# A change to a kernel

A Trainium2 kernel in raw Bass. Each change is traced through the code before it is run; then its result is given, and at the end why.

## The inputs

From the reference program:

~~~python
D_MODEL = 1024
BATCH = 1
SEQ = 1024
DEPTH = 2
F32 = jnp.float32
EPS = 1e-6
Q_BLOCK = 128
ROPE_THETA = 500000.0
ROT_FRACTION = 4
SSD_HEADS = 4
SSD_HEAD_DIM = 64
SSD_D_INNER = SSD_HEADS * SSD_HEAD_DIM
SSD_GROUPS = 2
SSD_STATE = 128
SSD_CONV = 4
SSD_CONV_DIM = SSD_D_INNER + 2 * SSD_GROUPS * SSD_STATE
SSD_CHUNK = 128
DSA_HEADS = 4
DSA_HEAD_DIM = 64
IDX_HEADS = 8
IDX_DIM = 64
IDX_TOPK_MAX = 256
MLA_HEADS = 4
MLA_Q_RANK = 256
MLA_KV_RANK = 128
MLA_NOPE = 64
MLA_ROPE = 32
MLA_V = 64
FOX_HEADS = 4
FOX_HEAD_DIM = 64
FOX_FORGET_BIAS_INIT = 2.0
MIX_WIDTH = SSD_D_INNER + DSA_HEADS * DSA_HEAD_DIM + MLA_HEADS * MLA_V + FOX_HEADS * FOX_HEAD_DIM
IN_COLS = sum(IN_SPLITS)
MOE_GROUPS = 4
MOE_EXPERTS_PER_GROUP = 8
MOE_EXPERTS = MOE_GROUPS * MOE_EXPERTS_PER_GROUP
MOE_TOPK = 2
MOE_FF = 256
MOE_BLOCK = 128
kernel_name = 'hybrid_ssd_dsa_mla_fox_hmoe'
~~~

The reference program's inputs, by name, type and shape:

~~~text
x: float32 [1, 1024, 1024]
positions: int32 [1, 1024]
norm_mix: float32 [2, 1024]
w_in: float32 [2, 1024, 3184]
ssd_conv_w: float32 [2, 4, 768]
ssd_conv_b: float32 [2, 768]
ssd_dt_bias: float32 [2, 4]
ssd_a_log: float32 [2, 4]
ssd_d: float32 [2, 4]
ssd_norm: float32 [2, 256]
mla_q_norm: float32 [2, 256]
mla_w_uq: float32 [2, 256, 384]
mla_kv_norm: float32 [2, 128]
mla_w_ukv: float32 [2, 128, 512]
fox_f_bias: float32 [2, 4]
w_out: float32 [2, 1024, 1024]
norm_ffn: float32 [2, 1024]
router_group_w: float32 [2, 1024, 4]
router_group_b: float32 [2, 4]
router_expert_w: float32 [2, 1024, 32]
router_expert_b: float32 [2, 32]
expert_w_gate: float32 [2, 32, 1024, 256]
expert_w_up: float32 [2, 32, 1024, 256]
expert_w_down: float32 [2, 32, 256, 1024]
final_norm: float32 [1024]
~~~

## The kernel

This version passes the check below. Parts that the changes do not touch are left out, as marked.

~~~python
from contextlib import ExitStack
import numpy as np
import concourse.bass as bass
from concourse import mybir
F32 = mybir.dt.float32
I32 = mybir.dt.int32
BF16 = mybir.dt.bfloat16
F16 = mybir.dt.float16
ALU = mybir.AluOpType
ACT = mybir.ActivationFunctionType
AX_X = mybir.AxisListType.X
P = 128
EPS = 1e-6
NEG = -1e30
DEPTH, SEQ, D = 2, 1024, 1024
T = SEQ // P
K = D // P
HALF = 512
NH, HD = 4, 64
CONV, CONV_DIM = 4, 768
CB = CONV_DIM // P
IDX_HEADS = 8
# ... lines 23 to 26 left out
EXPERTS = GROUPS * PER_GROUP
# ... lines 28 to 32 left out
NW = 4
QUADS = EXPERTS // NW
COLS = dict(z=(0, 256), xbc=(256, 1024), dt=(1024, 1028), dsa=(1028, 1412), idxq=(1412, 1924),
            idxk=(1924, 1996), mla=(1996, 2412), foxqk=(2412, 2924), foxv=(2924, 3180), foxf=(3180, 3184))
class Ring:
    def __init__(self):
        self.n = 0
    def next(self):
        self.n += 1
        return self.n - 1
class Chain:
    def __init__(self, eng, sem):
        self.eng, self.sem, self.n = eng, sem, 0
    def go(self, ins):
        self.n += 1
        ins.then_inc(self.sem, 1)
# ... lines 49 to 51 left out
def trunk(nc, x_in, positions, norm_mix, w_in, conv_w, conv_b, dt_bias, a_log, ssd_d, ssd_norm,
# ... lines 53 to 56 left out
    with ctx:
        def sb(name, shape, dt=F32):
            return ctx.enter_context(nc.sbuf_tensor(name, shape, dt))
        X = sb("residual", [P, T, D])
        HT = sb("normed_cols", [P, K, SEQ])
        YT = sb("heads_cols", [P, K, SEQ])
        WR = sb("w_ring", [P, 2, K, HALF])
# ... lines 64 to 68 left out
        before = sb("before", [P, P], BF16)
# ... lines 70 to 91 left out
        bits = sb("bits", [P, 31], I32)
        tok = sb("tok", [P, T])
        def g(off, *shape, dt=F32, parts=P):
            n = int(np.prod(shape))
            v = G[0:parts, off:off + n]
            if dt is not F32:
                v = v.bitcast(dt)
            if len(shape) == 2:
                v = v.rearrange("p (a b) -> p a b", a=shape[0])
            if len(shape) == 3:
                v = v.rearrange("p (a b c) -> p a b c", a=shape[0], b=shape[1])
            return v
        PS = [ctx.enter_context(nc.psum_tensor(f"bank{i}", [P, 2 * HALF], F32)) for i in range(4)]
        def bank(i):
            return PS[i // 2][:, (i % 2) * HALF:(i % 2 + 1) * HALF]
        layer_sems = []
        def sem(name):
            s = ctx.enter_context(nc.semaphore(name))
            layer_sems.append(s)
            return s
# ... lines 112 to 127 left out
        w_loaded = [sem("w_loaded0"), sem("w_loaded1")]
        w_used = sem("w_used")
# ... lines 130 to 135 left out
        proj_ready = sem("proj_ready")
        proj_taken = sem("proj_taken")
        vec_chain = sem("vec_chain")
        act_chain = sem("act_chain")
        pool_chain = sem("pool_chain")
        conv_done = sem("conv_done")
        silu_done = sem("silu_done")
        v2a = sem("vec_to_act")
        a2v = sem("act_to_vec")
# ... lines 145 to 155 stand in the diff
        ssd_scores = sem("ssd_scores")
        ssd_decay = sem("ssd_decay")
# ... lines 158 to 162 left out
        lg_ready = sem("lg_ready")
        lg_taken = sem("lg_taken")
        rel_ready = sem("rel_ready")
        rel_taken = sem("rel_taken")
# ... lines 167 to 213 left out
        def settled(eng, s, value):
            eng.wait_ge(s, value)
            eng.sem_inc(wait_carrier, 1)
# ... lines 217 to 227 left out
        CHUNKS = [
# ... lines 229 to 232 left out
            ([COLS["idxq"]], [("row", "idxq", 0, 512)]),
            ([COLS["mla"], COLS["foxf"]], [("row", "mla", 0, 420)]),
            ([COLS["foxqk"]], [("col", ("foxqk", b), b * P, P) for b in range(4)]),
            ([COLS["foxv"]], [("row", "foxv", 0, 256)]),
        ]
        SSD_CHUNKS, DSA_CHUNKS, LATER_CHUNKS = (0, 1, 2), (3, 4), (5, 6, 7)
# ... lines 239 to 244 stand in the diff
        N_STAGED = 3 * T
        def uses(chunks):
            for c in chunks:
                for use in CHUNKS[c][1]:
                    for part in range(T if use[0] == "row" else 2):
                        yield c, use, part, use == CHUNKS[c][1][-1] and part == (T if use[0] == "row" else 2) - 1
# ... lines 251 to 272 left out
        scores = g(0, 4224)
        vD = g(7744, T, HD)
        qTd = g(8256, 2, SEQ)
        kTd = g(10304, SEQ)
# ... lines 277 to 295 stand in the diff
        off = 0
        for t in range(2, T):
            S_OFF[t] = off
# ... lines 299 to 301 left out
        stage = YT[:, 2:4, :].rearrange("p a (b n) -> p (a b) n", b=2)
# ... lines 303 to 318 left out
        f_rows, f_tmp = (forget[:, i, :].rearrange("p (t h) -> p t h", t=T) for i in range(2))
# ... lines 320 to 325 left out
        KINDS = {
# ... lines 327 to 369 left out
        def _(sp):
# ... lines 371 to 382 left out
            with sp.Fori(0, DEPTH) as l:
                def load_chunk(c):
                    if c >= 2:
                        sp.wait_ge(w_used, c - 1)
                    at = 0
                    spans = CHUNKS[c][0] if c < OUT_CHUNK else [((c - OUT_CHUNK) * HALF, (c - OUT_CHUNK + 1) * HALF)]
                    src = w_in if c < OUT_CHUNK else w_out
# ... lines 390 to 399 left out
                for i, v in enumerate((dt_bias, a_log, f_bias)):
                    sp.dma_start(head_par[:, i, :], v[l, :].unsqueeze(0).to_broadcast([P, NH])).then_inc(params_in, 16)
                sp.dma_start(dskip[:, :], ssd_d[l, :].unsqueeze(0).to_broadcast([P, NH])).then_inc(params_in, 16)
                sp.dma_start(rbias[:, 0:GROUPS], rg_b[l, :].unsqueeze(0).to_broadcast([P, GROUPS])).then_inc(params_in, 16)
                sp.dma_start(rbias[:, GROUPS:], re_b[l, :].unsqueeze(0).to_broadcast([P, EXPERTS])).then_inc(params_in, 16)
                for c in range(1, 7):
                    load_chunk(c)
                first = sum(1 for _ in uses(SSD_CHUNKS + DSA_CHUNKS))
                later = list(uses(LATER_CHUNKS))
                for i, (c, use, part, last_use) in enumerate(later):
                    width, name, hs = use[3] if use[0] == "row" else HALF, use[1], slice(part * HALF, (part + 1) * HALF)
                    sp.wait_ge(proj_taken, first + i + 1)
                    if name == "mla":
                        dst, width = mla_dram[part * P:(part + 1) * P, :], 416
# ... lines 414 to 417 left out
                    sp.dma_start(dst, stage[:, i % 4, 0:width]).then_inc(stage_out[i % 4], 16)
                    if last_use and c + 2 != OUT_CHUNK:
                        load_chunk(c + 2)
                for i in range(4):
# ... lines 422 to 428 stand in the diff
                sp.dma_start(wukv[:, :], w_ukv[l]).then_inc(mla_w, 16)
                sp.wait_ge(fox_fixed, 1)
# ... lines 431 to 437 left out
                for i in range(2):
                    sp.dma_start(fox_v[i].rearrange("p t h d -> p t (h d)"),
                                 fox_v_dram[i * HALF:(i + 1) * HALF, :].rearrange("(t p) n -> p t n", p=P)).then_inc(fox_in, 16)
                reached(sp, PHASE["fox"])
                sp.dma_start(gain[:, :], norm_ffn[l, :].unsqueeze(0).to_broadcast([P, D])).then_inc(gain_in, 16)
# ... lines 443 to 449 left out
                sp.dma_start(gain[:, :], gains_dram[l + 1, :].unsqueeze(0).to_broadcast([P, D])).then_inc(gain_in, 16)
                sp.wait_ge(out_ready, 2 * T)
                def load_gu(e, s):
                    sp.dma_start(Wgu[s][:, 0, :, :], w_gate[l, e].rearrange("(p k) n -> p k n", k=K)).then_inc(gu_in[s], 16)
                    sp.dma_start(Wgu[s][:, 1, :, :], w_up[l, e].rearrange("(p k) n -> p k n", k=K)).then_inc(gu_in[s], 16)
# ... lines 455 to 497 left out
        def _(pool):
# ... lines 499 to 522 left out
            chain(pool.iota(bits[:, :], pattern=[[1, 31]], base=0, channel_multiplier=0))
            pool.sem_inc(setup_done, 1)
# ... lines 525 to 544 stand in the diff
                pool.wait_ge(idx_ready, 1)
                for e in range(EXPERTS):
# ... lines 547 to 577 left out
        def _(pe):
            tr = Ring()
            def turn(pieces, wait=None):
# ... lines 581 to 583 left out
                for col, rows, src in pieces:
                    last = pe.transpose(bank(4 + r % 2)[0:rows, col:col + src.shape[0]], src,
# ... lines 586 to 596 left out
            with pe.Fori(0, DEPTH) as l:
                tr, proj, lg, och = Ring(), Ring(), Ring(), Ring()
# ... lines 599 to 602 left out
                def project(chunks, before=lambda n: None):
                    for c, use, part, last_use in uses(chunks):
                        before(proj.n)
                        n = proj.next()
                        if n >= 4:
                            pe.wait_ge(proj_taken, n - 3)
                        pe.wait_ge(w_loaded[c % 2], 16 * sum(len(CHUNKS[x][0]) for x in range(c % 2, c + 1, 2)))
                        kind, _, at, width = use
                        for k in range(K):
                            w = WR[:, c % 2, k, at:at + width]
                            if kind == "row":
                                m = pe.matmul(proj_bank(n)[:, 0:width], HT[:, k, part * P:(part + 1) * P], w,
                                              start=(k == 0), stop=(k == K - 1))
                            else:
                                m = pe.matmul(proj_bank(n)[0:width, :], w, HT[:, k, part * HALF:(part + 1) * HALF],
                                              start=(k == 0), stop=(k == K - 1))
                        m.then_inc(proj_ready, 1)
                        if last_use:
                            pe.wait_ge(proj_ready, n + 1)
                            pe.sem_inc(w_used, 1)
# ... lines 623 to 712 left out
                def chunk_in(c):
# ... lines 714 to 723 left out
                    for h in range(NH):
                        at = ssd_dd[c % 2][:, h * P:(h + 1) * P]
# ... lines 726 to 774 left out
                        turn([(i * P, P, rowI[:, half * 4 + i, b * P:(b + 1) * P]) for i in range(4)])
# ... lines 776 to 794 stand in the diff
                barrier(pe, PHASE["dsa"])
# ... lines 796 to 804 left out
                for t in range(T):
                    ts = slice(t * P, (t + 1) * P)
                    n = proj.next()
                    pe.wait_ge(proj_taken, n - 3)
                    for k in range(2):
                        m = pe.matmul(proj_bank(n)[:, 0:NH * DQ], cqT[:, k, ts], wuq[:, k, :], start=(k == 0), stop=(k == 1))
                    m.then_inc(proj_ready, 1)
                    n = proj.next()
                    pe.wait_ge(proj_taken, n - 3)
                    pe.matmul(proj_bank(n), ckvT[:, ts], wukv[:, :], start=True, stop=True).then_inc(proj_ready, 1)
# ... lines 815 to 820 left out
                for c in range(2):
                    slot = (OUT_CHUNK + c) % 2
# ... lines 823 to 850 left out
                for b in range(T - 1):
                    later = T - 1 - b
# ... lines 853 to 861 left out
                def turn_x_lo(e, s, n):
                    pe.wait_ge(xg_in[s], n * 16)
                    wait_later(pe, x_lo, e)
                    for k in range(4):
                        m = pe.transpose(bank(0)[:, k * P:(k + 1) * P], xg[:, s, k:D:K], ident[:, :])
                    m.then_inc(x_turned_lo, 1)
                def turn_x_hi(e, s):
                    wait_later(pe, x_hi, e)
# ... lines 870 to 891 stand in the diff
                    wait_later(pe, y_hi, e)
                    for h in range(2):
                        for k in range(2):
                            m = pe.matmul(bank(6 + h)[:, :], aT[:, s, k, :], Wd[w][:, k, h * HALF:(h + 1) * HALF],
                                          start=(k == 0), stop=(k == 1))
# ... lines 897 to 915 stand in the diff
        @block.scalar
        def _(act):
# ... lines 918 to 929 left out
            def copy_to(dst, rows=P, width=HALF, scale=None):
                def put(b):
                    src = b[0:rows, 0:width]
                    if len(dst.shape) == 3:
                        src = src.rearrange("p (a b) -> p a b", a=dst.shape[1])
# ... lines 935 to 938 left out
            def norm_tile(t, n):
                act.activation(normed[:, t, :], X[:, t, :], ACT.Square, accum_out=ss[:, t:t + 1]).then_inc(squares, 1)
# ... lines 941 to 953 left out
            with act.Fori(0, DEPTH) as l:
                tr, proj, lg, och = Ring(), Ring(), Ring(), Ring()
# ... lines 956 to 1030 left out
                for c in range(T):
# ... lines 1032 to 1038 left out
                    for h in range(NH):
                        ins = act.activation(seg[:, c % 2, h * P:(h + 1) * P], ssd_dd[c % 2][:, h * P:(h + 1) * P], ACT.Exp,
                                             bias=nacr[:, c, h:h + 1])
# ... lines 1042 to 1058 left out
                for which in range(2):
                    for half in range(2):
                        take(copy_to((kTi, kTd)[which][:, half * HALF:(half + 1) * HALF]))
                for half in range(2):
                    for b in range(4):
# ... lines 1064 to 1100 stand in the diff
                def gates_and_squares(t, h):
                    if (t, h) == (3, 1):
                        act.wait_ge(v2a, 3)
                        chain(act.activation(f_tmp, f_tmp, ACT.Exp, scale=-1.0))
                        chain(act.activation(f_tmp, f_tmp, ACT.Ln, bias=1.0))
                        act.sem_inc(a2v, 1)
# ... lines 1107 to 1110 left out
                    if t == 5 or t == 6:
# ... lines 1112 to 1114 left out
                        act.activation(latent_sq, rowE[:, u, 0:256], ACT.Square, accum_out=ss[:, u:u + 1]).then_inc(squares, 1)
                        act.wait_ge(squares, sq + 1)
                        act.activation(latent_sq[:, 0:128], rowE[:, u, 256:384], ACT.Square,
                                       accum_out=rstd2[:, u:u + 1]).then_inc(squares, 1)
# ... lines 1119 to 1133 left out
                for t in range(T):
# ... lines 1135 to 1138 left out
                    act.activation(q_rows[:, t % 2, :], proj_bank(n)[:, 0:NH * DQ], ACT.Copy).then_inc(proj_taken, 1)
                    n = proj.next()
                    act.wait_ge(proj_ready, n + 1)
# ... lines 1142 to 1144 left out
                    act.activation(vM[:, t, :, :], kv[:, :, NOPE:], ACT.Copy).then_inc(proj_taken, 1)
# ... lines 1146 to 1159 left out
                chain(act.activation(sm[:, 5, :], sm[:, 5, :], ACT.Exp))
                act.sem_inc(a2v, 1)
# ... lines 1162 to 1191 stand in the diff
                    if t < T:
                        act.wait_ge(back_used, t + 1)
# ... lines 1194 to 1198 left out
        def _(dve):
# ... lines 1200 to 1204 left out
            dve.sem_inc(setup_zero, 1)
# ... lines 1206 to 1212 left out
            c1 = 6.28125
# ... lines 1214 to 1232 left out
            def copy_to(dst, rows=P, width=HALF, scale=None):
                def put(b):
                    src = b[0:rows, 0:width]
                    if len(dst.shape) == 3:
                        src = src.rearrange("p (a b) -> p a b", a=dst.shape[1])
# ... lines 1238 to 1261 left out
            with dve.Fori(0, DEPTH) as l:
# ... lines 1263 to 1303 left out
                            dve.tensor_scalar(st_[:, u % 4, 1:2], st_[:, u % 4, 0:1], -KINDS[kind]["scale"], None,
                                              ALU.mult).then_inc(max_ready, 1)
# ... lines 1306 to 1405 left out
                for half in range(2):
# ... lines 1407 to 1409 left out
                    dve.sem_inc(roped, 1)
# ... lines 1411 to 1421 left out
                rel = ATT_DSA[0]
                def score(t, j, i):
                    w = (t + 1) * P
                    s = scores[:, S_OFF[t]:S_OFF[t] + w]
                    lg.next()
                    dve.wait_ge(rel_ready, i + 1)
                    if j == 0:
                        ins = dve.tensor_scalar(s, rel[:, i % 2, 0:w], wI[:, t, j:j + 1], None, ALU.mult)
                    else:
                        ins = dve.scalar_tensor_tensor(s, rel[:, i % 2, 0:w], wI[:, t, j:j + 1], s, ALU.mult, ALU.add)
                    ins.then_inc(rel_taken, 1)
                    dve.wait_ge(rel_taken, i + 1)
# ... lines 1434 to 1450 stand in the diff
                    chain(dve.tensor_scalar(cand, want, -1.0, float(TOPK), ALU.mult, ALU.add))
# ... lines 1452 to 1494 stand in the diff
                    s = scores[:, S_OFF[t]:S_OFF[t] + w]
                    a, b = pick_a[:, 0:w], pick_b[:, 0:w]
                    th, above, left = cur[:, t - 2:t - 1], count[:, t - 2:t - 1], want[:, t - 2:t - 1]
                    if part == 0:
                        chain(dve.tensor_scalar(a, s, th, 0.0, ALU.is_gt, ALU.add, accum_out=above))
# ... lines 1500 to 1512 left out
                def pick_and_norm(t, h):
                    if (t, h) == (2, 3):
                        dve.wait_ge(proj_taken, n_proj)
                        chain(dve.tensor_tensor(f_rows, f_rows, per_row(2), ALU.add))
                        chain(dve.scalar_tensor_tensor(f_tmp, f_rows, -1.0, f_rows, ALU.mult, ALU.max))
                        dve.sem_inc(v2a, 1)
                    if (t, h) == (3, 3):
                        dve.wait_ge(a2v, 4)
                        chain(dve.scalar_tensor_tensor(f_rows, f_rows, 0.0, f_tmp, ALU.min, ALU.subtract))
                        dve.sem_inc(fox_logs, 1)
                    if (t, h) == (4, 0):
# ... lines 1524 to 1526 left out
                        dve.sem_inc(f_sums_in, 1)
                    if (t, h) == (4, 2):
                        rows_turn = tr.n
                        take(copy_to(forget_rows[:, 0, :], rows=T * NH, width=P))
                        dve.wait_ge(tr_taken[rows_turn % 2], rows_turn // 2 + 1)
                        chain(dve.tensor_scalar(forget_rows[:, 1, :], forget_rows[:, 0, :], -1.0, None, ALU.mult))
                        dve.sem_inc(fox_rows, 1)
                    if t < T - 2:
                        pick(t + 2, h)
                    if (t, h) == (T - 1, 0):
                        dve.wait_ge(squares, 3 * T)
                        chain(dve.tensor_scalar(ss2[:, :], ss[:, :], 1.0 / Q_RANK, EPS, ALU.mult, ALU.add))
                        chain(dve.tensor_scalar(rstd2[:, :], rstd2[:, :], 1.0 / KV_RANK, EPS, ALU.mult, ALU.add))
                        dve.sem_inc(mean_ready, 1)
# ... lines 1541 to 1553 left out
                dve.sem_inc(v2p, 1)
# ... lines 1555 to 1650 left out
                for k in range(2):
# ... lines 1652 to 1658 left out
                    dve.sem_inc(v2p, 1)
# ... lines 1660 to 1666 left out
                chain(dve.tensor_copy(idx_i, bank(2)[:, 0:SLOT_ROWS]))
                dve.sem_inc(idx_ready, 1)
# ... lines 1669 to 1697 stand in the diff
                    dve.wait_ge(back_in[t], 32)
# ... lines 1699 to 1701 left out
                    dve.sem_inc(back_used, 1)
# ... lines 1703 to 1735 left out
~~~

## The check

Each version is built for the chip and then run in the instruction-level simulator with its race detector on. The run must end, and the outputs must be finite and agree with the reference within bounds. A version can fail by a data race, a semaphore race, a deadlock, NaN or inf, wrong values, a read of memory that it has not written, or a refusal by the build. The simulator fills memory that was never written with NaN and refuses most reads of bytes that still belong to an earlier tile.

## Change 1, to the kernel above

~~~diff
--- before.py
+++ after.py
@@ -145,11 +145,10 @@
         v2p = sem("vec_to_pe")
         p2v = sem("pe_to_vec")
         stage_out = [sem(f"stage_out{i}") for i in range(4)]
-        picked = sem("picked")
-        early_start = sem("early_start")
-        early_masks = sem("early_masks")
-        early_counts = sem("early_counts")
-        early_done = sem("early_done")
+        search_ready = sem("search_ready")
+        trial_ready = sem("trial_ready")
+        trial_counted = sem("trial_counted")
+        search_done = sem("search_done")
         fox_fixed = sem("fox_fixed")
         fox_in = sem("fox_in")
         keys_split = sem("keys_split")
@@ -239,6 +238,8 @@
         OUT_CHUNK = len(CHUNKS)
         def proj_bank(n):
             return bank((n + 2) % 4)
+        def later_bank(n):
+            return bank(4 + n % 4)
         CONV_ORDER = (4, 5, 0, 1, 2, 3)
         PHASE = {name: i for i, name in enumerate(("ssd_proj", "dsa_proj", "dsa", "mla_proj",
                                                    "fox", "experts"))}
@@ -277,19 +278,26 @@
         kTd_odd = g(14656, SEQ)
         qTi = g(11328, 4, SEQ)
         kTi = g(15424, SEQ)
-        EARLY, MIDDLE, LATE = range(T - 1, T), range(T - 2, T - 1), range(2, T - 2)
-        flipped = {T - 2: YT[:, 6, 0:(T - 1) * P], T - 1: YT[:, 7, :]}
-        at = 11328
-        for t in LATE:
+        WIDE, NARROW = (T - 1, T - 2, T - 3), range(2, T - 3)
+        SCORE_ORDER = (T - 1, T - 4, T - 5, T - 6, T - 2, T - 3)
+        SLOTS = [(t, pair) for t in SCORE_ORDER for pair in range(IDX_HEADS // 2)]
+        flipped = {T - 3: g(5952, (T - 2) * P), T - 2: YT[:, 6, 0:(T - 1) * P], T - 1: YT[:, 7, :]}
+        junk = {}
+        at, junk_at = 4416, 6976
+        for t in NARROW:
             flipped[t] = g(at, (t + 1) * P)
+            junk[t] = g(junk_at, (t + 1) * P // 2, dt=BF16)
             at += (t + 1) * P
-        early_mask = g(6464, HALF, dt=BF16)
-        junk = [g(15680 + (t % 2) * HALF, HALF, dt=BF16) for t in range(T - 2)] + [g(6976, HALF, dt=BF16), early_mask]
+            junk_at += (t + 1) * P // 2
+        wide_junk = g(6976, HALF, dt=BF16)
+        sign_junk = g(16448, HALF, dt=BF16)
+        SIGN_SCALE = float(2 ** 24)
         pick_a, pick_b = g(6464, SEQ), g(16000, SEQ)
         kdup = YT[:, 4:6, :].rearrange("p a (t n) -> p a t n", t=T)
         wI = g(4224, T, 8)
         thr = g(4352, 6, 8)
         hit_i = g(4400, T - 2, dt=I32)
+        limit, trial_bias = g(4288, 8), g(4296, 8)
         ones_row = g(4928, SEQ)
         ATT_DSA = (YT[:, 4:6, :], YT[:, 6:8, :], g(5952, 2, 256))
         S_OFF = {}
@@ -422,7 +430,7 @@
                     sp.wait_ge(stage_out[i], 16 * N_STAGED // 4)
                 sp.wait_ge(proj_taken, first + len(later))
                 sp.dma_start(HT[0:HD, :, :], fox_qk_dram.rearrange("(h d) s -> d h s", d=HD)).then_inc(fox_in, 16)
-                sp.wait_ge(picked, 1)
+                sp.wait_ge(lg_taken, (T - 2) * IDX_HEADS)
                 sp.dma_start(rowE[:, :, :], mla_dram.rearrange("(t p) n -> p t n", p=P)).then_inc(mla_w, 16)
                 sp.wait_ge(w_used, OUT_CHUNK - 1)
                 sp.dma_start(wuq[:, :, :], w_uq[l].rearrange("(k p) n -> p k n", p=P)).then_inc(mla_w, 16)
@@ -525,20 +533,40 @@
             layer_end(pool, -1)
             with pool.Fori(0, DEPTH) as l:
                 chain = Chain(pool, pool_chain)
-                cols = slice(EARLY[0] - 2, EARLY[-1] - 1)
-                count, want, cur, cand, hit = (thr[:, i, cols] for i in (0, 2, 3, 4, 5))
-                pool.wait_ge(early_start, 1)
+                proposals, trials = Ring(), Ring()
+                def propose(t, b):
+                    cur, cand, bias = thr[:, 3, t - 2:t - 1], thr[:, 4, t - 2:t - 1], trial_bias[:, t - 2:t - 1]
+                    chain(pool.tensor_tensor(cand.bitcast(I32), cur.bitcast(I32), bits[:, b:b + 1], ALU.add))
+                    pool.tensor_scalar(bias, cand, -SIGN_SCALE, None, ALU.mult).then_inc(trial_ready, 1)
+                    pool.wait_ge(trial_ready, proposals.next() + 1)
+                def decide(t):
+                    count, cur, cand, hit = (thr[:, i, t - 2:t - 1] for i in (0, 3, 4, 5))
+                    pool.wait_ge(trial_counted, trials.next() + 1)
+                    chain(pool.tensor_scalar(hit, count, limit[:, t - 2:t - 1], cand, ALU.is_ge, ALU.mult))
+                    chain(pool.tensor_scalar(cur, cur, hit, None, ALU.max))
+                first, second, third = WIDE
+                pool.wait_ge(search_ready, 1)
                 for b in range(30, -1, -1):
-                    chain(pool.tensor_tensor(cand.bitcast(I32), cur.bitcast(I32), bits[:, b:b + 1].to_broadcast([P, len(EARLY)]), ALU.add))
-                    pool.tensor_scalar(early_mask, flipped[T - 1], cand, None, ALU.is_ge).then_inc(early_masks, 1)
-                    pool.wait_ge(early_counts, 31 - b)
-                    chain(pool.tensor_scalar(hit, count, want, cand, ALU.is_ge, ALU.mult))
-                    chain(pool.tensor_scalar(cur, cur, hit, None, ALU.max))
-                pool.sem_inc(early_done, 1)
+                    propose(first, b)
+                    decide(first)
+                pool.sem_inc(search_done, 1)
+                pool.wait_ge(search_ready, 3)
+                propose(second, 30)
+                propose(third, 30)
                 pool.wait_ge(lg_taken, (T - 2) * IDX_HEADS)
-                chain(pool.memset(kTd_odd[0:HD, :], 0.0))
-                chain(pool.tensor_copy(kTd_odd[HD:2 * HD, :], kTd[HD:2 * HD, :]))
-                pool.memset(kTd[HD:2 * HD, :], 0.0).then_inc(keys_split, 1)
+                for b in range(30, -1, -1):
+                    for t in (second, third):
+                        decide(t)
+                        if b > 0:
+                            propose(t, b - 1)
+                    if b == 24:
+                        chain(pool.memset(kTd_odd[0:HD, :], 0.0))
+                    if b == 20:
+                        chain(pool.tensor_copy(kTd_odd[HD:2 * HD, :], kTd[HD:2 * HD, :]))
+                    if b == 16:
+                        pool.memset(kTd[HD:2 * HD, :], 0.0).then_inc(keys_split, 1)
+                        pool.wait_ge(keys_split, 1)
+                pool.sem_inc(search_done, 2)
                 pool.wait_ge(proj_taken, sum(1 for _ in uses(SSD_CHUNKS + DSA_CHUNKS + LATER_CHUNKS)))
                 pool.memset(HT[64:66, :, :], 1.0).then_inc(fox_fixed, 1)
                 pool.wait_ge(h2_out, 16 * T)
@@ -776,19 +804,48 @@
                 barrier(pe, PHASE["dsa_proj"])
                 pe.wait_ge(tr_taken[(tr.n - 1) % 2], (tr.n - 1) // 2 + 1)
                 pe.wait_ge(tr_taken[tr.n % 2], (tr.n - 2) // 2 + 1)
-                for t in reversed(range(2, T)):
-                    for j in range(IDX_HEADS):
-                        n = lg.next()
-                        if n >= 2:
-                            pe.wait_ge(lg_taken, n - 1)
-                        lo = (j % 2) * 64
-                        for c0 in range(0, (t + 1) * P, HALF):
-                            c1 = min(c0 + HALF, (t + 1) * P)
-                            m = pe.matmul(PS[n % 2][:, c0:c1], qTi[lo:lo + 64, j // 2, t * P:(t + 1) * P],
-                                          kTi[lo:lo + 64, c0:c1], start=True, stop=True)
-                        m.then_inc(lg_ready, 1)
-                pe.wait_ge(lg_taken, lg.n)
-                project(LATER_CHUNKS)
+                later = list(uses(LATER_CHUNKS))
+                def index_pair(slot):
+                    t, pair = SLOTS[slot]
+                    n = lg.next()
+                    lg.next()
+                    free = n if t >= 4 or SLOTS[slot - 1][0] >= 4 else n - 2
+                    if slot >= 1:
+                        pe.wait_ge(lg_taken, free)
+                    at = (slot % 2) * HALF if t < 4 else 0
+                    for c0 in range(0, (t + 1) * P, HALF):
+                        c1 = min(c0 + HALF, (t + 1) * P)
+                        for i in range(2):
+                            m = pe.matmul(PS[i][:, at + c0:at + c1], qTi[i * 64:i * 64 + 64, pair, t * P:(t + 1) * P],
+                                          kTi[i * 64:i * 64 + 64, c0:c1], start=True, stop=True)
+                    m.then_inc(lg_ready, 2)
+                def project_half(group, half):
+                    c, use, part, last_use = later[group]
+                    if half == 0:
+                        n = proj.next()
+                        pe.wait_ge(proj_taken, n - 3)
+                        pe.wait_ge(w_loaded[c % 2], 16 * sum(len(CHUNKS[x][0]) for x in range(c % 2, c + 1, 2)))
+                    n = proj.n - 1
+                    kind, _, at, width = use
+                    for k in range(4 * half, 4 * half + 4):
+                        w = WR[:, c % 2, k, at:at + width]
+                        if kind == "row":
+                            m = pe.matmul(later_bank(n)[:, 0:width], HT[:, k, part * P:(part + 1) * P], w,
+                                          start=(k == 0), stop=(k == K - 1))
+                        else:
+                            m = pe.matmul(later_bank(n)[0:width, :], w, HT[:, k, part * HALF:(part + 1) * HALF],
+                                          start=(k == 0), stop=(k == K - 1))
+                    if half == 1:
+                        m.then_inc(proj_ready, 1)
+                        if last_use:
+                            pe.wait_ge(proj_ready, n + 1)
+                            pe.sem_inc(w_used, 1)
+                for slot in range(len(SLOTS)):
+                    index_pair(slot)
+                    project_half(slot // 2, slot % 2)
+                for group in range(len(SLOTS) // 2, len(later)):
+                    project_half(group, 0)
+                    project_half(group, 1)
                 pe.wait_ge(proj_taken, proj.n)
                 pe.wait_ge(keys_split, 1)
                 attend("dsa", extra=forget_sums)
@@ -870,22 +927,20 @@
                     for k in range(4):
                         m = pe.transpose(bank(1)[:, k * P:(k + 1) * P], xg[:, s, 4 + k:D:K], ident[:, :])
                     m.then_inc(x_turned, 1)
-                def expert(e, w, s, n, nx, last=False):
+                def gate_up(e, w, s, n):
                     pe.wait_ge(x_lo, e + 1)
                     pe.wait_ge(x_hi, e + 1)
                     pe.wait_ge(gu_in[w], 32 * n)
                     for k in range(K):
                         m = pe.matmul(bank(2 + s)[:, :], xgT[:, s, k, :], Wgu[w][:, :, k, :], start=(k == 0), stop=(k == K - 1))
                     m.then_inc(gu_done, 1)
-                    if not last:
-                        turn_x_lo(e + 1, 1 - s, nx)
+                def turn_a(e, s):
                     pe.wait_ge(act_done, e + 1)
                     wait_later(pe, a_taken, e)
                     for k in range(2):
                         m = pe.transpose(bank(4)[:, k * P:(k + 1) * P], av[:, s, k:FF:2], ident[:, :])
                     m.then_inc(a_turned, 1)
-                    if not last:
-                        turn_x_hi(e + 1, 1 - s)
+                def down(e, w, s, n):
                     pe.wait_ge(a_taken, e + 1)
                     pe.wait_ge(dn_in[w], 16 * n)
                     wait_later(pe, y_lo, e)
@@ -897,19 +952,32 @@
                     m.then_inc(dn_done, 1)
                 turn_x_lo(0, 0, 1)
                 turn_x_hi(0, 0)
-                def quad_of(q, last=False):
+                def quad_of(q, first=False, last=False):
                     for w in range(NW):
-                        expert(q * NW + w, w, w % 2, q + 1, q * 2 + ((w + 1) // 2 + 1), last=last and w == NW - 1)
-                quad_of(0)
+                        e, s, nx = q * NW + w, w % 2, q * 2 + ((w + 1) // 2 + 1)
+                        gate_up(e, w, s, q + 1)
+                        finish = not (first and w == 0)
+                        if finish:
+                            turn_a(e - 1, 1 - s)
+                        if not (last and w == NW - 1):
+                            turn_x_lo(e + 1, 1 - s, nx)
+                            turn_x_hi(e + 1, 1 - s)
+                        if finish:
+                            down(e - 1, (w - 1) % NW, 1 - s, q + 1 if w else q)
+                quad_of(0, first=True)
                 with pe.Fori(1, QUADS - 1) as quad:
                     quad_of(quad)
                 quad_of(QUADS - 1, last=True)
+                turn_a(EXPERTS - 1, 1)
+                down(EXPERTS - 1, NW - 1, 1, QUADS)
                 n_over = pe.value_load(over_i[0:1, 0:1], min_val=0, max_val=OVER)
                 with pe.Fori(0, OVER) as j:
                     with pe.If(n_over > j):
                         turn_x_lo(j + EXPERTS, 0, j + (EXPERTS // 2 + 1))
                         turn_x_hi(j + EXPERTS, 0)
-                        expert(j + EXPERTS, 0, 0, j + (QUADS + 1), None, last=True)
+                        gate_up(j + EXPERTS, 0, 0, j + (QUADS + 1))
+                        turn_a(j + EXPERTS, 0)
+                        down(j + EXPERTS, 0, 0, j + (QUADS + 1))
                 barrier(pe, PHASE["experts"])
                 turn_normed(T)
                 layer_end(pe, l)
@@ -1064,37 +1132,57 @@
                         take(copy_to(qTi[:, b, half * HALF:(half + 1) * HALF]))
                 barrier(act, PHASE["dsa_proj"])
                 rel = ATT_DSA[0]
-                i = 0
-                early = Ring()
-                def early_count():
-                    act.wait_ge(early_masks, early.next() + 1)
-                    act.activation(early_mask, early_mask, ACT.Copy, accum_out=thr[:, 0, T - 3:T - 2]).then_inc(early_counts, 1)
-                for t in reversed(range(2, T)):
-                    for j in range(IDX_HEADS):
+                later = list(uses(LATER_CHUNKS))
+                trials = Ring()
+                def relu_pair(slot):
+                    t, _ = SLOTS[slot]
+                    w, at = (t + 1) * P, (slot % 2) * HALF if t < 4 else 0
+                    for i in range(2):
                         n = lg.next()
                         act.wait_ge(lg_ready, n + 1)
-                        if i >= 2:
-                            act.wait_ge(rel_taken, i - 1)
-                        act.activation(rel[:, i % 2, 0:(t + 1) * P], PS[n % 2][:, 0:(t + 1) * P], ACT.Relu).then_inc(rel_ready, 1)
-                        i += 1
-                        act.wait_ge(rel_ready, i)
+                        if slot >= 1:
+                            act.wait_ge(rel_taken, n - 1)
+                        act.activation(rel[:, i, 0:w], PS[i][:, at:at + w], ACT.Relu).then_inc(rel_ready, 1)
+                        act.wait_ge(rel_ready, n + 1)
                         act.sem_inc(lg_taken, 1)
-                        if t not in EARLY and i % 2 == 0:
-                            early_count()
-                for i, (c, use, part, _) in enumerate(uses(LATER_CHUNKS)):
+                def sign_count(t):
+                    w = (t + 1) * P
+                    act.wait_ge(trial_ready, trials.next() + 1)
+                    act.activation(sign_junk[:, 0:w], flipped[t], ACT.Sign, bias=trial_bias[:, t - 2:t - 1], scale=SIGN_SCALE,
+                                   accum_out=thr[:, 0, t - 2:t - 1]).then_inc(trial_counted, 1)
+                    act.wait_ge(trial_counted, trials.n)
+                def put_later(i):
+                    _, use, part, _ = later[i]
                     n = proj.next()
                     name, width = use[1], use[3] if use[0] == "row" else HALF
-                    if early.n < 31:
-                        early_count()
                     act.wait_ge(proj_ready, n + 1)
                     if i >= 4:
                         act.wait_ge(stage_out[i % 4], 16 * (i // 4))
                     scale = HD ** -0.5 if name in (("foxqk", 0), ("foxqk", 1)) else 1.0
                     if name == "mla":
                         width = 416
-                        act.activation(f_rows[:, part, :], proj_bank(n)[:, 416:420], ACT.Copy)
-                    act.activation(stage[:, i % 4, 0:width], proj_bank(n)[:, 0:width], ACT.Copy,
+                        act.activation(f_rows[:, part, :], later_bank(n)[:, 416:420], ACT.Copy)
+                    act.activation(stage[:, i % 4, 0:width], later_bank(n)[:, 0:width], ACT.Copy,
                                    scale=scale).then_inc(proj_taken, 1)
+                first, second, third = WIDE
+                for slot in range(len(SLOTS)):
+                    relu_pair(slot)
+                    if slot >= 2 and slot % 2 == 0:
+                        put_later(slot // 2 - 1)
+                    if 4 <= slot < 16:
+                        sign_count(first)
+                        sign_count(first)
+                    if 16 <= slot < 23:
+                        sign_count(first)
+                put_later(len(SLOTS) // 2 - 1)
+                i = len(SLOTS) // 2
+                for b in range(30, -1, -1):
+                    sign_count(second)
+                    sign_count(third)
+                    if b % 2 == 1 and i < len(later):
+                        put_later(i)
+                        i += 1
+                assert i == len(later)
                 def put_forget_sums(b):
                     return act.activation(f_sums.rearrange("p (h t) -> p t h", h=NH),
                                           b[:, 0:T * NH].rearrange("p (t h) -> p t h", t=T), ACT.Copy)
@@ -1162,30 +1250,33 @@
                 def take_x(e, s):
                     act.wait_ge(x_turned_lo, e + 1)
                     act.activation(xgT[:, s, 0:4, :], bank(0).rearrange("p (k n) -> p k n", k=4), ACT.Copy).then_inc(x_lo, 1)
-                def expert(e, s, last=False):
+                def gate(e, s):
                     act.wait_ge(gu_done, e + 1)
                     act.activation(sg[:, s, :], bank(2 + s)[:, 0:FF], ACT.Silu).then_inc(gate_done, 1)
-                    if not last:
-                        take_x(e + 1, 1 - s)
                 def take_y(e, s, n):
                     act.wait_ge(dn_done, e + 1)
                     wait_later(act, y_out[s], n * 16)
                     act.activation(yb[:, s, 0:HALF], bank(6), ACT.Copy).then_inc(y_lo, 1)
                 take_x(0, 0)
-                def quad_of(q, last=False):
+                def quad_of(q, first=False, last=False):
                     for w in range(NW):
-                        expert(q * NW + w, w % 2, last=last and w == NW - 1)
-                        take_y(q * NW + w, w % 2, q * 2 + w // 2)
-                quad_of(0)
+                        e, s = q * NW + w, w % 2
+                        gate(e, s)
+                        if not (last and w == NW - 1):
+                            take_x(e + 1, 1 - s)
+                        if not (first and w == 0):
+                            take_y(e - 1, 1 - s, q * 2 + (w - 1) // 2)
+                quad_of(0, first=True)
                 with act.Fori(1, QUADS - 1) as quad:
                     quad_of(quad)
                 quad_of(QUADS - 1, last=True)
+                take_y(EXPERTS - 1, 1, EXPERTS // 2 - 1)
                 act.wait_ge(idx_ready, 1)
                 n_over = act.value_load(over_i[0:1, 0:1], min_val=0, max_val=OVER)
                 with act.Fori(0, OVER) as j:
                     with act.If(n_over > j):
                         take_x(j + EXPERTS, 0)
-                        expert(j + EXPERTS, 0, last=True)
+                        gate(j + EXPERTS, 0)
                         take_y(j + EXPERTS, 0, j + EXPERTS // 2)
                 barrier(act, PHASE["experts"])
                 for t in range(T + 1):
@@ -1434,17 +1525,20 @@
                     if j == IDX_HEADS - 1:
                         d = s[:, t * P:(t + 1) * P]
                         chain(dve.tensor_tensor(d, d, causal[:, :], ALU.add))
+                def row_of(t):
+                    return scores[:, S_OFF[t]:S_OFF[t] + (t + 1) * P]
                 def counts(tiles, src, limit):
                     for t in tiles:
-                        if t - tiles[0] >= 2:
-                            dve.wait_ge(vec_chain, chain.n - 1)
-                        chain.go(dve.tensor_scalar(junk[t][:, 0:(t + 1) * P], src(t), limit(t), 0.0, ALU.is_ge, ALU.add,
+                        to = junk[t] if t in NARROW else wide_junk[:, 0:(t + 1) * P]
+                        if t in WIDE:
+                            dve.wait_ge(vec_chain, chain.n)
+                        chain.go(dve.tensor_scalar(to, src(t), limit(t), 0.0, ALU.is_ge, ALU.add,
                                                    accum_out=thr[:, 0, t - 2:t - 1]))
                     dve.wait_ge(vec_chain, chain.n)
                 def search_start(tiles):
                     cols = slice(tiles[0] - 2, tiles[-1] - 1)
                     count, sign, want, cur, cand, hit = (thr[:, i, cols] for i in range(6))
-                    counts(tiles, lambda t: scores[:, S_OFF[t]:S_OFF[t] + (t + 1) * P], lambda t: 0.0)
+                    counts(tiles, row_of, lambda t: 0.0)
                     chain(dve.tensor_scalar(hit, count, float(TOPK), None, ALU.is_ge))
                     chain(dve.tensor_scalar(sign, hit, 2.0, -1.0, ALU.mult, ALU.add))
                     chain(dve.tensor_scalar(want, tok[:, tiles[0]:tiles[-1] + 1], float(2 - TOPK), None, ALU.add))
@@ -1452,43 +1546,53 @@
                     chain(dve.tensor_tensor(cand, cand, hit, ALU.mult))
                     chain(dve.tensor_tensor(want, want, cand, ALU.add))
                     for t in tiles:
-                        s = scores[:, S_OFF[t]:S_OFF[t] + (t + 1) * P]
-                        chain(dve.tensor_scalar(flipped[t], s, thr[:, 1, t - 2:t - 1], None, ALU.mult))
+                        chain(dve.tensor_scalar(flipped[t], row_of(t), thr[:, 1, t - 2:t - 1], None, ALU.mult))
                         d = flipped[t][:, t * P:(t + 1) * P]
                         chain(dve.scalar_tensor_tensor(d, causal[:, :], 2.0, d, ALU.mult, ALU.add))
                     chain(dve.memset(cur.bitcast(I32), 0))
-                def search_bit(tiles, b):
+                def wide_start(t):
+                    search_start(range(t, t + 1))
+                    chain(dve.tensor_scalar(limit[:, t - 2:t - 1], thr[:, 2, t - 2:t - 1], 2.0, float(-1 - (t + 1) * P),
+                                            ALU.mult, ALU.add))
+                    dve.sem_inc(search_ready, 1)
+                def exact_step(tiles, trial):
                     cols = slice(tiles[0] - 2, tiles[-1] - 1)
-                    count, sign, want, cur, cand, hit = (thr[:, i, cols] for i in range(6))
-                    chain(dve.tensor_tensor(cand.bitcast(I32), cur.bitcast(I32), bits[:, b:b + 1].to_broadcast([P, len(tiles)]), ALU.bitwise_or))
+                    count, want, cur, cand = (thr[:, i, cols] for i in (0, 2, 3, 4))
+                    chain(dve.tensor_tensor(cand.bitcast(I32), cur.bitcast(I32), trial.to_broadcast([P, len(tiles)]), ALU.add))
                     counts(tiles, lambda t: flipped[t], lambda t: thr[:, 4, t - 2:t - 1])
                     chain(dve.tensor_tensor(hit_i[:, cols], count, want, ALU.is_ge))
                     chain(dve.copy_predicated(cur.bitcast(I32), hit_i[:, cols], cand.bitcast(I32)))
-                i = 0
+                def search_bit(b):
+                    exact_step(NARROW, bits[:, b:b + 1])
+                def wide_end(tiles, searches):
+                    dve.wait_ge(search_done, searches)
+                    exact_step(tiles, bits[:, 0:1])
+                    cols = slice(tiles[0] - 2, tiles[-1] - 1)
+                    sign, cur = thr[:, 1, cols], thr[:, 3, cols]
+                    chain(dve.scalar_tensor_tensor(cur, cur, float(2.0 ** -126), cur, ALU.is_ge, ALU.mult))
+                    chain(dve.tensor_tensor(cur, cur, sign, ALU.mult))
                 b = 30
-                for t in reversed(range(2, T)):
-                    for j in range(IDX_HEADS):
-                        score(t, j, i)
-                        i += 1
-                        if t in LATE and t > LATE[0]:
-                            search_bit(MIDDLE, b)
-                            b -= 1
-                    if t in EARLY:
-                        search_start(EARLY)
-                        dve.sem_inc(early_start, 1)
-                    if t in MIDDLE:
-                        search_start(MIDDLE)
+                for slot, (t, pair) in enumerate(SLOTS):
+                    for i in range(2):
+                        score(t, 2 * pair + i, 2 * slot + i)
+                    if pair == IDX_HEADS // 2 - 1:
+                        if t in WIDE:
+                            wide_start(t)
+                        elif t == NARROW[0]:
+                            search_start(NARROW)
+                    if slot >= 16:
+                        search_bit(b)
+                        b -= 1
                 while b >= 0:
-                    search_bit(MIDDLE, b)
+                    search_bit(b)
                     b -= 1
-                search_start(LATE)
-                for b in range(30, -1, -1):
-                    search_bit(LATE, b)
+                    if b == 4:
+                        wide_end(range(T - 1, T), 1)
+                wide_end(range(T - 3, T - 1), 3)
+                narrow = slice(NARROW[0] - 2, NARROW[-1] - 1)
+                chain(dve.tensor_tensor(thr[:, 3, narrow], thr[:, 3, narrow], thr[:, 1, narrow], ALU.mult))
                 count, sign, want, cur = (thr[:, i, 0:T - 2] for i in range(4))
-                dve.sem_inc(picked, 1)
-                dve.wait_ge(early_done, 1)
                 n_proj = sum(1 for _ in uses(SSD_CHUNKS + DSA_CHUNKS + LATER_CHUNKS))
-                chain(dve.tensor_tensor(cur, cur, sign, ALU.mult))
                 chain(dve.memset(ones_row, 1.0))
                 def pick(t, part):
                     w = (t + 1) * P
@@ -1669,29 +1773,40 @@
                 def take_x(e, s):
                     dve.wait_ge(x_turned, e + 1)
                     dve.tensor_copy(xgT[:, s, 4:8, :], bank(1).rearrange("p (k n) -> p k n", k=4)).then_inc(x_hi, 1)
-                def expert(e, s, n, last=False):
+                def gated(e, s):
                     dve.wait_ge(gate_done, e + 1)
                     dve.tensor_tensor(av[:, s, :], sg[:, s, :], bank(2 + s)[:, FF:2 * FF], ALU.mult).then_inc(act_done, 1)
+                def take_a(e, s):
                     dve.wait_ge(a_turned, e + 1)
                     dve.tensor_copy(aT[:, s, :, :], bank(4)[:, 0:2 * P].rearrange("p (k n) -> p k n", k=2)).then_inc(a_taken, 1)
-                    if not last:
-                        take_x(e + 1, 1 - s)
+                def take_y(e, s, n):
                     dve.wait_ge(dn_done, e + 1)
                     wait_later(dve, y_out[s], n * 16)
                     dve.tensor_copy(yb[:, s, HALF:], bank(7)).then_inc(y_hi, 1)
                 take_x(0, 0)
-                def quad_of(q, last=False):
+                def quad_of(q, first=False, last=False):
                     for w in range(NW):
-                        expert(q * NW + w, w % 2, q * 2 + w // 2, last=last and w == NW - 1)
-                quad_of(0)
+                        e, s = q * NW + w, w % 2
+                        if not (first and w == 0):
+                            take_a(e - 1, 1 - s)
+                        gated(e, s)
+                        if not (last and w == NW - 1):
+                            take_x(e + 1, 1 - s)
+                        if not (first and w == 0):
+                            take_y(e - 1, 1 - s, q * 2 + (w - 1) // 2)
+                quad_of(0, first=True)
                 with dve.Fori(1, QUADS - 1) as quad:
                     quad_of(quad)
                 quad_of(QUADS - 1, last=True)
+                take_a(EXPERTS - 1, 1)
+                take_y(EXPERTS - 1, 1, EXPERTS // 2 - 1)
                 n_over = dve.value_load(over_i[0:1, 0:1], min_val=0, max_val=OVER)
                 with dve.Fori(0, OVER) as j:
                     with dve.If(n_over > j):
                         take_x(j + EXPERTS, 0)
-                        expert(j + EXPERTS, 0, j + EXPERTS // 2, last=True)
+                        gated(j + EXPERTS, 0)
+                        take_a(j + EXPERTS, 0)
+                        take_y(j + EXPERTS, 0, j + EXPERTS // 2)
                 barrier(dve, PHASE["experts"])
                 dve.wait_ge(gain_in, 32)
                 def combine(t):
~~~

### Trace

1. Hunks in order.
- Semaphores: `picked` and `early_*` give way to `search_ready`, `trial_ready`, `trial_counted` and `search_done`.
- Banks: `later_bank` gives banks 4..7.
- Layout: new `flipped`, `junk`, `wide_junk`, `sign_junk`, `limit` and `trial_bias`, plus `SLOTS`.
- Sync: the `rowE` load waits on `lg_taken` 48.
- Pool: two threshold searches with `propose` and `decide`.
- PE: index pairs interleaved with half projections, and the expert skewed by one.
- ACT: `relu_pair`, `sign_count`, `put_later`, and the skewed expert.
- DVE: the narrow search, `exact_step`, `wide_end`, and the skewed expert.

2. Space in G.
- `scores` holds 384+512+640+768+896+1024 = 4224 words. `wI` ends at 4288, `limit` is 4288..4296, `trial_bias` ends at 4304, and `thr` runs 4352..4400.
- Narrow `flipped` takes 1536 words, 4416..5952. `flipped[5]` is 5952..6720.
- `junk` is 6976..7168, ..7424, ..7744, ending where `vD` starts.
- `sign_junk` is 16448..16960, just past `kTi` (15424..16448) and below the end of `pick_b` at 17024.
- `wide_junk` overlaps `junk[2]` and most of `junk[3]`, but `counts` ends with `dve.wait_ge(vec_chain, chain.n)`, and a wide tile waits before it writes.
- Names in left-out lines cannot be placed.

3. Index PSUM. Tile order is 7,4,3,2,6,5, with n = 2*slot.
- Slot 1 waits for `lg_taken` 2, so the whole of both PS tensors is free.
- Slot 8 (t=3, after t=4) waits 16. Slot 9 waits 16 and writes the upper half, last read at slot 7. Slot 10 waits 18, which is slot 8 taken. Slot 16 waits 32, everything taken.
- The two row groups write PS[0] and PS[1], never one bank.
- A single `then_inc(lg_ready, 2)` sits on the last matmul. The Trainium skill's TensorE page says matmuls complete in program order, so this covers the pair. An increment of 2 is unusual, and no printed line refuses it.

4. `rel` ring. At n=8 ACT waits `rel_taken` 7, and buffer 0 was last read by n=6. At n=2 it waits 1, and at n=47 it waits 46. Each wait names exactly the previous user.

5. Projections.
- There are 24 groups (8+8+8). PE does 12 in the slots and 12 after. For group g it waits `proj_taken` n-3, which from group 4 on frees bank 4+n%4.
- ACT takes group 0 at slot 2, group 10 at slot 22, and group 11 after. The odd b values number 15, enough for 12..23, so the assert holds.
- Group 4 on PE at slot 8 needs group 0 taken at ACT slot 2, so there is no cycle.
- Chunk 7 loads after group 7 leaves, and PE needs it at group 16.
- The accumulation left open between halves is alone in its bank, so index matmuls with `start=True` clear other banks only.

6. Trial handshake.
- ACT counts the first tile twice in slots 4..15 (24) and once in slots 16..22 (7), giving 31. Pool makes 31 proposals.
- Does the first trial deadlock? `trial_ready` 1 needs `search_ready` 1, which DVE gives after slot 3. That needs only `rel` values ACT has already produced.
- Second and third: proposals 32 and 33, then `decide(second)` waits counted 32, proposal 34, decide 33, proposal 35. ACT waits 32, 33, 34, 35. On the last bit nothing is proposed, giving 93 on both sides.
- `trial_bias` and the count cell are rewritten only after the matching count or decision. The path from DVE through Pool to ACT orders `flipped[7]`.

7. Sign arithmetic.
- The sum is 2*gt+eq-w and the limit is 2*want-1-w. With eq 0 or 1 the test equals gt+eq >= want.
- With more ties the trial at v can be refused, leaving v-1, and `exact_step` with `bits[:, 0:1]` adds one.
- The scale 2^24 is a power of two, so the sign is kept. The mask at -3e30 becomes about -5e37, still finite.

8. DVE integer addition. `exact_step` runs `dve.tensor_tensor(cand.bitcast(I32), cur.bitcast(I32), ..., ALU.add)`, where the removed line used `bitwise_or`.
- The Trainium skill's VectorE page says integers are computed in fp32 and are exact only below 2^24. The GPSIMD page allows exact int32 add on Pool.
- For a threshold near 0.5 the pattern has top bit 29, so multiples of 64 survive. Bits 30..6 are exact. If the add is computed in fp32, for b=5 a tie rounds to cur or cur+64, and the latter was already refused. For b<5 cand would then equal cur and acceptance would change nothing. The narrow threshold would then be short by at most 63 ulps.
- In the wide end, cur+1 would likewise round up and be refused, or round down and lower cur by at most about 32 ulps.

9. Effect of step 8.
- `pick` counts `s > th`. With sign +1 a slightly low threshold still admits exactly the top 256.
- With sign -1, th=-cur would sit slightly above the wanted score. The strict count would give 255 and no equal would remain, so one key, the weakest of 256, would drop.
- That would be one attention term of roughly 1/256 in one quarter of the mixed width, on part of the rows. It would be finite and small, though a near tie in routing could enlarge it. The bounds are not printed.

10. Narrow search count. Slots 16..23 do bits 30..23 and the `while` does 22..0, 31 in all. `wide_end` for tile 7 runs when b reaches 4, after `search_done` 1, and tiles 5 and 6 after 3. Each column is multiplied by its sign once.

11. Moved waits.
- The `rowE` load now follows `lg_taken` 48, when the index matmuls are finished. No printed `flipped` tile lies over qTi any longer.
- `kTd_odd` (14656..15680) is written by Pool after the same wait.
- `pick_b` overlays `sign_junk`, and DVE reaches it only after `search_done` 3, which follows the last count.

12. Expert skew, e=5, s=1.
- `gate_up(5)` writes bank 3. Its readers for e=3 finished by act_done 4, which `turn_a(3)` waited on.
- `turn_a(4)` waits act_done 5, and `down(4)` uses Wd[0] with n=2 (q=1, w=1).
- `take_a(4)` overwrites aT[0] after `take_y(2)` saw dn_done 3. `take_y(3)` at w=0 has n = 2*1-1 = 1, matching one earlier odd expert.
- DVE order (take_a, gated, take_x, take_y) matches the PE order without a cycle. The gather loop on Pool is left out. PE now needs gather e+1 before down(e-1).

13. Weighing. Synchronisation, banks and bytes close wherever they are printed. The riskiest new access is the `sign_junk`/`trial_bias` exchange, closed by `pool.wait_ge(trial_counted, trials.next() + 1)`. The live doubt is the DVE add, whose loss, if any, may be absorbed by the bounds or show as wrong values. The forecast is a narrow pass, with wrong values as the main alternative.

Verdict before the run: it passes the check (chance of passing: 56 in 100).

### Result

The version passed the check.

## Why change 1 passed

A near version failed with a data race:

~~~text
RaceCondition: Serialization hazard (Pool instruction with Q7 core 4 reading SBUF partitions 64-79 then Pool instruction with Q7 core 0 reading SBUF partitions 64-79): the earlier instruction is Pool instruction #238 and engine Pool is only synchronized with Pool instructions through #237 when the current instruction issues; two Q7 cores both reading, or both writing, the same 16 SBUF partitions at the same time can corrupt data and hang the Pool engine (seen on trn2 hardware). Make the Pool engine wait for the earlier instruction's completion before it issues the current one.
Earlier instruction:
[cut]
~~~

From that version to this one (the hunks that bear on the fault; 4 others are left out):

~~~diff
--- before.py
+++ after.py
@@ -534,9 +534,10 @@
             with pool.Fori(0, DEPTH) as l:
                 chain = Chain(pool, pool_chain)
-                trials = Ring()
+                proposals, trials = Ring(), Ring()
                 def propose(t, b):
                     cur, cand, bias = thr[:, 3, t - 2:t - 1], thr[:, 4, t - 2:t - 1], trial_bias[:, t - 2:t - 1]
                     chain(pool.tensor_tensor(cand.bitcast(I32), cur.bitcast(I32), bits[:, b:b + 1], ALU.add))
                     pool.tensor_scalar(bias, cand, -SIGN_SCALE, None, ALU.mult).then_inc(trial_ready, 1)
+                    pool.wait_ge(trial_ready, proposals.next() + 1)
                 def decide(t):
                     count, cur, cand, hit = (thr[:, i, t - 2:t - 1] for i in (0, 3, 4, 5))
@@ -565,4 +566,5 @@
                     if b == 16:
                         pool.memset(kTd[HD:2 * HD, :], 0.0).then_inc(keys_split, 1)
+                        pool.wait_ge(keys_split, 1)
                 pool.sem_inc(search_done, 2)
                 pool.wait_ge(proj_taken, sum(1 for _ in uses(SSD_CHUNKS + DSA_CHUNKS + LATER_CHUNKS)))
~~~

The easiest place to break was Pool's own order around the key split. `propose` ends in a `tensor_scalar` into `trial_bias` that reads `cand` on partitions 0 to 127, so core 4 reads 64-79. At `b == 20` the next Pool instruction is `pool.tensor_copy(kTd_odd[HD:2 * HD, :], kTd[HD:2 * HD, :])`. It starts at partition 64, so its core 0 reads 64-79.

The near version had only `then_inc(trial_ready, 1)` there, a signal ACT waited on but Pool did not. Its message fits this pair: core 4 then core 0, with Pool synchronized through #237. Likely #238 is the bias write of `propose(third, 19)` and #237 its chained add.

The passing version adds `pool.wait_ge(trial_ready, proposals.next() + 1)`. Proposals and increments match one for one, 93 in all, so each wait names the instruction just issued.

`pool.wait_ge(keys_split, 1)` covers the mirror case: the memset of `kTd[HD:2 * HD, :]` writes 64-79 with core 0, and the next `decide` writes `hit` there with core 4. The version without that wait alone was not run.

The trace in hindsight. The forecast was right, but no step asked whether Pool waits for its own instructions. Step 6 followed the trial handshake between Pool and ACT, and step 13 closed the riskiest access with the `trial_counted` wait, which does not cover the bias `tensor_scalar` of `propose(third, 19)` before the copy.

Step 2 is false in "overlaps `junk[2]` and most of `junk[3]`": `wide_junk` is 6976..7488, so it covers all of `junk[3]` (7168..7424) and 64 words of `junk[4]`. The wait it names still closes the overlap.

The doubt of steps 8 and 9 over the DVE integer add is settled only so far: outputs stayed within the bounds in the simulator. Whether the add was exact there, or on a chip, is not shown. Step 12 left the Pool gather loop open, as unprinted.

To carry over. When Pool work on partitions starting at 64 is slipped between Pool instructions starting at 0, check that Pool itself has a wait that covers the instruction just before each switch of start partition, or an explicit drain; a signal only another engine waits on does not serve by itself.
